# A change to a kernel

A Trainium2 kernel in Tile. Each change is traced through the code before it is run; then its result is given, and at the end why.

## The inputs

From the reference program:

~~~python
D_MODEL = 1024
BATCH = 1
SEQ = 1024
DEPTH = 1
SB_HEADS = 8
SB_HEAD_DIM = 64
SB_WIDTH = SB_HEADS * SB_HEAD_DIM
Q_BLOCK = 128
DN_HEADS = 4
DN_HEAD_DIM = 128
DN_WIDTH = DN_HEADS * DN_HEAD_DIM
CONV_K = 4
CHUNK = 64
N_EXPERTS = 16
N_GROUPS = 4
EXPERTS_PER_GROUP = N_EXPERTS // N_GROUPS
TOP_K = 2
D_EXPERT = 512
ROUTE_BLOCK = 128
DEEPNORM_ALPHA = (2 * DEPTH) ** 0.25
DEEPNORM_BETA = (8 * DEPTH) ** -0.25
LN_EPS = 1e-5
NORM_EPS = 1e-6
PROJ_SPLITS = (SB_WIDTH, SB_WIDTH, SB_WIDTH, DN_WIDTH, DN_WIDTH, DN_WIDTH, DN_WIDTH, DN_HEADS, DN_HEADS, D_MODEL, D_MODEL)
VALUE_COLS = (2, 5)
PROJ_WIDTH = sum(PROJ_SPLITS)
kernel_name = "stickbreak_gdn_gated_hybrid_moe"
_drawn_inputs = setup_inputs
def setup_inputs(seed: int = 0) -> dict:
    key = jax.random.key(seed)
    ks = jax.random.split(key, 20)
    f32 = jnp.float32
    L, D, E, F = DEPTH, D_MODEL, N_EXPERTS, D_EXPERT
    nrm = lambda k, shape: jax.random.normal(k, shape, f32)
    x = nrm(ks[0], (BATCH, SEQ, D))
    col_scale = jnp.concatenate([jnp.full((wd,), DEEPNORM_BETA if i in VALUE_COLS else 1.0, f32) for i, wd in enumerate(PROJ_SPLITS)])
    w_in = nrm(ks[1], (L, D, PROJ_WIDTH)) * (D ** -0.5) * col_scale
    conv_w = nrm(ks[2], (L, CONV_K, 3 * DN_WIDTH)) * (CONV_K ** -0.5)
    a_log = jnp.log(jax.random.uniform(ks[3], (L, DN_HEADS), f32, 1.0, 16.0))
    dt = jnp.exp(jax.random.uniform(ks[4], (L, DN_HEADS), f32, math.log(1e-3), math.log(1e-1)))
    dt_bias = dt + jnp.log(-jnp.expm1(-dt))
    onorm_g = 1.0 + 0.02 * nrm(ks[5], (L, DN_HEAD_DIM))
    w_br_a = nrm(ks[6], (L, SB_WIDTH, D)) * (SB_WIDTH ** -0.5) * DEEPNORM_BETA
    w_br_b = nrm(ks[7], (L, DN_WIDTH, D)) * (DN_WIDTH ** -0.5) * DEEPNORM_BETA
    w_o = nrm(ks[8], (L, D, D)) * (D ** -0.5) * DEEPNORM_BETA
    ln1_g = 1.0 + 0.02 * nrm(ks[9], (L, D))
    ln1_b = 0.01 * nrm(ks[10], (L, D))
    w_router = nrm(ks[11], (D, E)) * (D ** -0.5)
    router_bias = 0.01 * nrm(ks[12], (E,))
    w_gate = nrm(ks[13], (L, E, D, F)) * (D ** -0.5) * DEEPNORM_BETA
    w_up = nrm(ks[14], (L, E, D, F)) * (D ** -0.5) * DEEPNORM_BETA
    w_down = nrm(ks[15], (L, E, F, D)) * (F ** -0.5) * DEEPNORM_BETA
    ln2_g = 1.0 + 0.02 * nrm(ks[16], (L, D))
    ln2_b = 0.01 * nrm(ks[17], (L, D))
    return {"x": x, "w_in": w_in, "conv_w": conv_w, "a_log": a_log, "dt_bias": dt_bias, "onorm_g": onorm_g, "w_br_a": w_br_a, "w_br_b": w_br_b, "w_o": w_o, "ln1_g": ln1_g, "ln1_b": ln1_b, "w_router": w_router, "router_bias": router_bias, "w_gate": w_gate, "w_up": w_up, "w_down": w_down, "ln2_g": ln2_g, "ln2_b": ln2_b}
def setup_inputs(seed=0):
    import zlib
    import numpy as np
    out = dict(_drawn_inputs(seed))
    spreads = {}
    factors = {'onorm_g': 28.582, 'ln1_b': 4.713, 'router_bias': 3.047, 'ln2_g': 8.167, 'ln2_b': 16.442}
    for name, (base, spread) in spreads.items():
        noise = np.random.default_rng([zlib.crc32(name.encode()), seed]).standard_normal(out[name].shape)
        drawn = base * np.exp(spread * noise) if base else spread * noise
        out[name] = __import__('jax').numpy.asarray(drawn.astype(out[name].dtype))
    for name, factor in factors.items():
        out[name] = (out[name] * factor).astype(out[name].dtype)
    return out
~~~

## The kernel

This version passes the check below. Parts that the changes do not touch are left out, as marked.

~~~python
import math
from contextlib import ExitStack
import concourse.bass as bass
import concourse.tile as tile
from concourse import mybir
import concourse._compat as _compat
def _warn_once_fixed(msg, *args, **kwargs):
    kwargs.pop("level", None)
_compat.warn_once_per_call_stack = _warn_once_fixed
_compat.log.warn_once_per_call_stack = _warn_once_fixed
try:
    bass.log.warn_once_per_call_stack = _warn_once_fixed
except Exception:
    pass
FT = mybir.dt.float32
FR = mybir.dt.float32r
BF = mybir.dt.bfloat16
I32 = mybir.dt.int32
AF = mybir.ActivationFunctionType
OP = mybir.AluOpType
AX = mybir.AxisListType
P = 128
D = 1024
S = 1024
NB = S // P
KT = D // P
# ... lines 27 to 29 left out
NE = 16
FE = 512
# ... lines 32 to 40 left out
    for _, c in ap.ap[1:]:
# ... lines 42 to 71 left out
        for lst, wr in ((ins, False), (outs, True)):
# ... lines 73 to 77 left out
class Engine:
    def __init__(self, clk, name, real):
        self.clk, self.name, self.real = clk, name, real
    def __getattr__(self, op):
        fn = getattr(self.real, op)
        def call(*args, **kw):
            aps = [a for a in args if isinstance(a, bass.AP)]
            outs = [kw[k] for k in ("out", "accum_out") if isinstance(kw.get(k), bass.AP)]
            ins = [a for k, a in kw.items() if isinstance(a, bass.AP) and k not in ("out", "accum_out")]
# ... lines 87 to 95 left out
            if "dma" in op:
                cost = 128.0 * n * 4 / 330.0 + 150.0
                lat = LATI if kw.get("compute_op") is not None else LATD
                if eng == "G":
                    self.clk.eng["G"] = self.clk.eng.get("G", 0.0) + 1000.0
                eng = "D"
            elif eng == "T":
# ... lines 103 to 105 left out
                elif dt == FR:
                    cost = 0.427 * max(_free(o), 252)
                elif dt == FT:
# ... lines 109 to 111 left out
            elif eng == "V":
                fast = op in ("tensor_scalar", "tensor_copy", "memset")
                cost = 65.0 + n * (0.53 if fast else 1.05) * KV
            elif eng == "A":
# ... lines 116 to 127 left out
KA = 1.218
KP = 288.192
LATX = 83.495
LATD = 1873.998
LATI = 8000.0
NEW = 15
NER = 8
NM = 43
NL = 2
SPARE = 3
# ... lines 138 to 148 stand in the diff
DOWN = ((0, 0), (0, 1), (1, 0), (1, 1), (2, 0), (3, 0), (2, 1), (3, 1))
FILLS = (2, 1, 0, 2, 1, 0, 1, 0, 0, 1, 0, 1, 1, 1, 0, 1)
EARLY = 3
FIRSTF = (0, 0, 0, 2, 1, 0, 1, 1, 0, 1, 2, 1, 0, 1, 1, 1)
LA = 10
LB = 10
LC = 6
HOLD = 4
NH = 6
RES = 2
RESF = 3
def build(ctx, tc, x, w_in, conv_w, a_log, dt_bias, onorm_g, w_br_a, w_br_b, w_o, ln1_g, ln1_b,
          w_router, router_bias, w_gate, w_up, w_down, ln2_g, ln2_b, out, dbg=None, stop=None):
    nc = tc.nc
    clk = Clock()
    V, A, G, T, Q = (Engine(clk, n, e) for n, e in (("V", nc.vector), ("A", nc.scalar), ("G", nc.gpsimd),
                                                    ("T", nc.tensor), ("Q", nc.sync)))
    dbg = dbg or {}
    kp = ctx.enter_context(tc.tile_pool(name="consts", bufs=1))
    dp = ctx.enter_context(tc.tile_pool(name="dram", bufs=1, space=bass.MemoryType.DRAM))
    mp = ctx.enter_context(tc.tile_pool(name="slots", bufs=1, reuse_waits="tile"))
    few = ctx.enter_context(tc.tile_pool(name="few", bufs=3, reuse_waits="tile"))
    first = ExitStack()
    tp = first.enter_context(tc.tile_pool(name="small", bufs=3))
    pst = ExitStack()
    pool = {"ps": pst.enter_context(tc.tile_pool(name="psum", bufs=8, space=bass.MemoryType.PSUM))}
    class Slots:
        def __init__(self, pool, tag, width, count):
            self.width, self.open, self.base = width, [], {}
            self.add(pool, tag, count)
        def add(self, pool, tag, count):
            for i in range(count):
                place = [pool, f"{tag}{i}", None]
                self.open.append(place)
                self.get([P, self.width], place=place)
                place[2] = self.base.popitem()[1][1]
                self.open.append(place)
        def get(self, shape, dt=FT, name=None, place=None):
            place = place or min(self.open, key=lambda a: clk.ready(_span(a[2]), False))
            self.open.remove(place)
            pool, tag, _ = place
            t = pool.tile([P, self.width], dt, name=tag, tag=tag)
            _SAME[t.tensor.name] = tag
            v = t[:shape[0], :math.prod(shape[1:])]
            if len(shape) > 2:
                d = "abcd"[:len(shape) - 1]
                v = v.rearrange(f"p ({' '.join(d)}) -> p {' '.join(d)}", **dict(zip(d, shape[1:])))
            place[2] = t
            self.base[id(v)] = (place, v)
            return v
        def free(self, *views):
            for v in views:
                self.open.append(self.base.pop(id(v))[0])
    m4 = Slots(mp, "m", 1024, NM)
    m2 = Slots(mp, "h", 512, NH)
    new, drop = m4.get, m4.free
    def ps(shape, dt=FT, name="p", tag="ps"):
        return pool[tag].tile(shape, dt, name=name, tag=tag)
    def view(ap, off, dims):
        return bass.AP(tensor=ap.tensor, offset=ap.offset + off, ap=dims)
    def copy(o, i, scale=1.0):
        A.activation(o, i, AF.Copy, scale=scale)
    def lo_part(lo, src, hi):
        V.tensor_tensor(lo, src, hi.bitcast(FT), op=OP.subtract)
    def rsqrt_(o, src, n, mul, eps, post=None):
        t = tp.tile([P, n], FT, name="rs", tag="rs")
        V.tensor_scalar(t, src, mul, eps, op0=OP.mult, op1=OP.add)
# ... lines 216 to 218 left out
    def once(shape, dt=FT, name="c"):
        return tp.tile(list(shape), dt, name=name, tag=name, bufs=1)
    jp = new([P, P], I32, "jp")
    G.iota(jp, pattern=[[1, P]], base=0, channel_multiplier=-1)
    ident = kp.tile([P, P], FT, name="ident")
    V.tensor_scalar(ident, jp, 0.0, None, op0=OP.is_equal)
    uinc = once([P, P], name="uinc")
    V.tensor_scalar(uinc, jp, 0.0, None, op0=OP.is_ge)
    lstr = once([P, P], name="lstr")
    V.tensor_scalar(lstr, jp, 0.0, None, op0=OP.is_lt)
    ustr_b = kp.tile([P, P], BF, name="ustr_b")
    V.tensor_scalar(ustr_b, jp, 0.0, None, op0=OP.is_gt)
# ... lines 231 to 237 left out
    G.iota(pidx, pattern=[[0, 1]], base=0, channel_multiplier=1)
    cidx = new([P, P], I32, "cidx")
    G.iota(cidx, pattern=[[1, P]], base=0, channel_multiplier=0)
    lvl = []
    pbi = once([P, 4], I32, "pbi")
    pb = once([P, 4], name="pb")
# ... lines 244 to 255 left out
        V.tensor_tensor(m, m, uinc, op=OP.mult)
# ... lines 257 to 286 left out
    def need(k, halves=0):
        def short():
            j = busy[0]
            first_ = j is head[0] or urgent and not j[2]
            spare = 0 if first_ else RES if j[2] else RESF
# ... lines 292 to 296 left out
    def run_jobs(jobs, width, fillers=()):
        jobs = list(jobs)
        active = []
        fill = list(fillers)
# ... lines 301 to 345 left out
        def get(self, c0):
            if all(k != c0 for k, _ in self.ready):
                spare, self.spare = self.spare, 0
                for group in (self.order, self.raw):
                    for i, k in enumerate(group):
                        if (k if group is self.order else k[0]) == c0:
                            group.insert(0, group.pop(i))
                if all(k != c0 for k, _ in self.raw):
                    self.load()
                    self.raw.insert(0, self.raw.pop())
                self.split()
                self.spare = spare
            i = next(i for i, (k, _) in enumerate(self.ready) if k == c0)
            return self.ready.pop(i)[1]
# ... lines 360 to 375 left out
        T.matmul(pt, lh, rh, start=first, stop=False)
        T.matmul(pt, lh, rl, start=False, stop=False)
        T.matmul(pt, ll, rh, start=False, stop=last)
# ... lines 379 to 382 left out
        for half in range(2):
# ... lines 384 to 402 left out
    pt = ps([P, 48], name="pcw")
# ... lines 404 to 413 left out
    beta, g, egc, egd, last, negc = (sm(n) for n in ("beta", "g", "egc", "egd", "last", "negc"))
# ... lines 415 to 418 left out
        pt = ps([P, NB, 8], name="pba")
# ... lines 420 to 428 left out
        V.tensor_scalar(t1, t1, 1.0, None, op0=OP.add)
# ... lines 430 to 433 left out
        V.tensor_tensor(t1, t1, xa, op=OP.min)
        A.activation(t1, t1, AF.Exp)
        V.tensor_scalar(t2, t1, 2.0, None, op0=OP.add)
        V.reciprocal(t2, t2)
        V.tensor_tensor(t1, t1, t2, op=OP.mult)
        V.tensor_tensor(t2, t1, t1, op=OP.mult)
# ... lines 440 to 443 left out
        V.scalar_tensor_tensor(t3, t3, 2.0, t1, op0=OP.mult, op1=OP.mult)
        V.tensor_scalar(xa, xa, 0.0, None, op0=OP.max)
        V.tensor_tensor(t3, t3, xa, op=OP.add)
# ... lines 447 to 450 left out
        pt = ps([P, 3, HB * NB], name="pgc")
# ... lines 452 to 482 left out
        pt = ps([P, 4, P], name="pn")
# ... lines 484 to 492 left out
        for half in range(2):
# ... lines 494 to 508 left out
    def job_gdn(h):
# ... lines 510 to 529 left out
        for half in range(2):
            back(half, 0, kn)
            yield 0
        for half in range(2):
# ... lines 534 to 536 left out
        for half in range(2):
# ... lines 538 to 546 left out
        for half in range(2):
# ... lines 548 to 612 left out
        for li, m in enumerate(lvl):
            yield from need(1, 2)
            lt = new([P, NB, P], FT, "lt")
            V.tensor_tensor(lt, at, m[:, None, :].to_broadcast([P, NB, P]), op=OP.mult)
            yield R(X, lt)
            ys = []
            for half in range(2):
                py = ps([P, 4, P], name="py")
# ... lines 621 to 696 left out
        while h not in spilled:
# ... lines 698 to 707 left out
        for half in range(2):
# ... lines 709 to 769 left out
    def job_att(p):
# ... lines 771 to 774 left out
        def use_k(sl, pt):
            for i in range(2):
                src = pt[64 * i:64 * i + 64]
# ... lines 778 to 781 left out
        def use_q(sl, pt):
            for i in range(2):
                src = pt[64 * i:64 * i + 64]
# ... lines 785 to 792 left out
        units = [(i2, hd) for i2 in range(4) for hd in range(2)]
        am = {}
        def stage_a(u):
            i2, hd = u
            for tb in (2 * i2, 2 * i2 + 1):
# ... lines 798 to 810 left out
                G.affine_select(kt[:, n - P:n], kt[:, n - P:n], pattern=[[-1, P]], compare_op=OP.is_gt,
                                fill=1.0, base=0, channel_multiplier=1)
                G.affine_select(bt[:, n - P:n], bt[:, n - P:n], pattern=[[-1, P]], compare_op=OP.is_gt,
                                fill=0.0, base=0, channel_multiplier=1)
# ... lines 815 to 819 left out
        def stage_b(u):
# ... lines 821 to 829 left out
            def av(hi, lo, jp):
                vt = vst[hh, jp][:, :, hl, :]
                for part in (hi, lo):
                    for sb in range(2):
                        lst_ = jp == i2 and part is lo and sb == 1
                        if jp == i2 and sb == 1:
                            T.matmul(po[:, P:], vt[:, sb, :], part[:, 256:384], start=False, stop=lst_)
                        else:
                            T.matmul(po, vt[:, sb, :], part[:, 256 * sb:256 * sb + 256],
                                     start=(jp == 0 and part is hi and sb == 0), stop=lst_)
            for jp in range(i2 + 1):
                pt = ps([P, 512], name="paT")
                for sb in range(2):
                    s0 = (2 * jp + sb) * P
                    for tt in range(2):
# ... lines 845 to 850 left out
                        T.transpose(pt[:, o0:o0 + P], a[tt][:, s0:s0 + P], ident)
                w = 384 if jp == i2 else 512
                yield from need(0, 2)
                hi = m2.get([P, 512], FR, "ahi")
                lo = m2.get([P, 512], FR, "alo")
                copy(hi[:, :w], pt[:, :w])
                lo_part(lo[:, :w], pt[:, :w], hi[:, :w])
                yield 0
                if pend is not None:
                    yield R(pend[1])
                    av(*pend)
                    m2.free(*pend[:2])
# ... lines 863 to 867 left out
            m2.free(*pend[:2])
            t = tp.tile([P, 2 * P], FT, name="osum", tag="osum", bufs=2)
            r = slice(64 * hd, 64 * hd + 64)
            copy(t[r], po[64:])
            V.tensor_tensor(oa[r, 256 * i2:256 * i2 + 256], po[:64], t[r], op=OP.add)
            yield 0
        yield from stage_a(units[0])
        for i, u in enumerate(units):
            if i + 1 < len(units):
                yield from stage_a(units[i + 1])
# ... lines 878 to 880 left out
        drop(oa, *kh, *kl, *qs)
        if p % 2:
            drop(*(vst.pop((p // 2, b2)) for b2 in range(NB // 2)))
        if "oa" in dbg:
            Q.dma_start(dbg["oa"][p], oa)
    make = {"d": lambda i: job_decay(), "g": job_gdn, "v": job_v, "a": job_att}
    jobs = [make[j[0]](int(j[1])) for j in JOBS.split()]
    left = run_jobs(jobs, WIDTH, [[job_fill(), 0.0, False]])
    if stop == "att":
        return
# ... lines 891 to 897 stand in the diff
    rb, cw1, bw1 = (rc[:, i] for i in range(3))
    io16 = kp.tile([P, NE], FT, name="io16")
    ebase = kp.tile([1, NE], BF, name="ebase")
    pair = kp.tile([P, NB, 2, 2], FT, name="pair")
    ohs = kp.tile([P, NB + 1, NE], BF, name="ohs")
    cnt = kp.tile([1, NE], I32, name="cnt")
    gs8 = kp.tile([P, 2, 8], FT, name="gs8")
    oh0, slot0 = [], []
    tok2 = kp.tile([P, NB, 2], BF, name="tok2")
    ix0 = kp.tile([P, 2], I32, name="ix0")
    lnp = kp.tile([P, 2, KT], FT, name="lnp")
    def route_consts():
        Q.dma_start(wr, w_router.rearrange("(k p) e -> p k e", p=P))
        Q.dma_start(rb, view(router_bias, 0, [[0, P], [1, NE]]))
        for i, src in enumerate((ln1_g, ln1_b)):
            Q.dma_start(lnp[:, i, :], view(src, 0, [[1, P], [P, KT]]))
        G.iota(io16, pattern=[[1, NE]], base=0, channel_multiplier=0, allow_small_or_imprecise_dtypes=True)
        G.iota(ebase, pattern=[[S, NE]], base=0, channel_multiplier=0, allow_small_or_imprecise_dtypes=True)
        for j in range(2):
            G.iota(pair[:, :, j, 0], pattern=[[P, NB]], base=-S * j, channel_multiplier=1,
                   allow_small_or_imprecise_dtypes=True)
        oh0.append(m4.get([P, 1024]))
        oh0.append(oh0[0].bitcast(BF).rearrange("p (t s) -> p t s", t=NB))
        slot0.append(m2.get([P, 512]))
        G.iota(slot0[0][:, :2 * P], pattern=[[1, 2 * P]], base=-2 * S, channel_multiplier=0, allow_small_or_imprecise_dtypes=True)
        for t in range(NB):
            V.memset(tok2[:, t, 0:1], float(P * t - S))
        G.iota(tok2[:, :, 1], pattern=[[0, NB]], base=0, channel_multiplier=1, allow_small_or_imprecise_dtypes=True)
        V.memset(ohs[:, 0, :], 0.0)
        V.memset(gs8, -BIG)
        z = new([P, D], FT, "zero")
# ... lines 929 to 936 stand in the diff
            V.memset(li, 0.0)
            if j == 0:
                V.memset(li[:, :, 0], float(S))
            Q.dma_start(lst[j].rearrange("(p s) c -> p (s c)", p=P), li.rearrange("p s c -> p (s c)"))
            drop(li)
        wk = new([P, KT + 2, NE])
        t, cs = wk[:, :KT], wk[:, KT:]
        for dst, i in ((t, 1), (wr, 0)):
            V.tensor_tensor(dst, wr, lnp[:, i, :, None].to_broadcast([P, KT, NE]), op=OP.mult)
        for i, src in enumerate((wr, t)):
            V.tensor_reduce(cs[:, i], src.rearrange("p k e -> p e k"), axis=AX.X, op=OP.add)
        csum.append(wk)
    csum = []
    def route_sums():
        wk = csum.pop()
        pt = ps([P, 2, NE], name="pcs")
# ... lines 953 to 955 left out
    mg_d = dp.tile([KT, P, S], FT, name="mg_d")
# ... lines 957 to 969 left out
    def load_wo(k):
        raw = new([P, D], FT, "woraw")
# ... lines 972 to 978 left out
    def load_m(tb, k0=0, k1=KT):
        if tb not in mt:
            mt[tb] = new([P, KT, P]), new([P, KT, P], FR), new([P, KT, P], FR)
        Q.dma_start(mt[tb][0][:, k0:k1, :], view(mg_d, tb * P + k0 * P * S, [[S, P], [P * S, k1 - k0], [1, P]]))
    def split_m(tb, k0=0, k1=KT):
        raw, h, l = (t[:, k0:k1, :] for t in mt[tb])
        copy(h, raw)
# ... lines 986 to 988 left out
    def merge(d, sg):
# ... lines 990 to 994 left out
        for i in (1, 0):
            for half in range(2):
                sl = slice(512 * half, 512 * half + 512)
# ... lines 998 to 1028 left out
    def wo_half(tb, half, ks=range(KT)):
# ... lines 1030 to 1033 left out
    class Post:
# ... lines 1035 to 1038 left out
        def start(self):
            self.hx = m4.get([P, D])
            self.hT = m4.get([P, KT, P])
            self.sw = tp.tile([P, 8], FT, name="lnw", tag="lnw")
# ... lines 1043 to 1049 left out
        def stats(self):
            sw = self.sw
# ... lines 1052 to 1055 left out
        def turn(self, half, eng=None):
# ... lines 1057 to 1068 left out
        def choose(self):
            tb, w, sc, sw, rs, pl = self.tb, self.w, self.sc, self.sw, self.rs, self.pl
# ... lines 1071 to 1091 left out
            m1, m2, m3 = (w[:, 8, 4 * i:4 * i + 4] for i in range(3))
# ... lines 1093 to 1103 left out
            ix = tp.tile([P, 8], mybir.dt.uint32, name="ix", tag="ix")
# ... lines 1105 to 1125 left out
        def rank(self):
# ... lines 1127 to 1136 left out
            for j in range(2):
                V.scalar_tensor_tensor(jk, oh2[:, j], 1.0, ex, op0=OP.mult, op1=OP.mult,
                                       accum_out=sc[:, 24 + j:25 + j])
# ... lines 1140 to 1156 left out
            for j in range(2):
                V.scalar_tensor_tensor(jk, oh2[:, j], 1.0, pp_, op0=OP.mult, op1=OP.mult,
                                       accum_out=sc[:, 26 + j:27 + j])
# ... lines 1160 to 1195 left out
    while left and filling:
        next(left[0][0])
    ctx.enter_context(tc.manual_schedule())
    def late_fill(i, c0, acts):
        pair_ = w_fill.get(c0)
        h, l = (t.rearrange("p (k c) -> p k c", k=KT) for t in pair_)
        for half in range(2):
            sl = slice(half * 512, half * 512 + 512)
            pt = ps([P, 512], name="pj")
# ... lines 1205 to 1210 left out
            for _ in range(min(2, len(acts))):
                acts.pop(0)()
            t = m2.get([P, 512])
            copy(t, pt)
            A.dma_start(spill[i][:, sl], t)
            m2.free(t)
# ... lines 1217 to 1220 left out
    def act_split_o(i):
        oh[i], ol[i] = split_slot(oraw.pop(i))
    seq = (4, 5, 6, 7, 0, 1, 2, 3)
    acts = [w_mrg.load, lambda: first_g.extend(load_g(0)), w_mrg.load]
    for j, i in enumerate(seq):
        acts.append(lambda i=i: act_load_o(i))
# ... lines 1227 to 1231 left out
    acts += [lambda: [A.activation(t, t, AF.Sigmoid) for t in first_g], route_consts]
    for n, c0 in enumerate([c for c, _ in w_fill.ready + w_fill.raw] + w_fill.order):
# ... lines 1234 to 1236 left out
    tp = few
    late_pool = ctx.enter_context(tc.tile_pool(name="late", bufs=1, reuse_waits="tile"))
    m4.add(late_pool, "l", NL)
# ... lines 1240 to 1247 left out
    if stop == "merge":
        return
    for tb in range(2):
        load_m(tb, 7)
    for tb in range(2):
        split_m(tb, 7)
    for ks in (range(0, 7), (7,)):
        for tb in range(2):
            for half in range(2):
                wo_half(tb, half, ks)
# ... lines 1258 to 1268 stand in the diff
            if i < 8:
                fh, gu, kh = i // 4, (i // 2) % 2, i % 2
                q.dma_start(raw.rearrange("p (k c) -> p k c", k=4),
                            view(w_up if gu else w_gate, (e * D + 4 * kh * P) * FE + 256 * fh,
                                 [[FE, P], [P * FE, 4], [1, 256]]))
            else:
# ... lines 1275 to 1281 stand in the diff
            ehigh.append((k, h))
            epos[1] += 1
    def e_low():
        if ehigh:
            k, h = ehigh.pop(0)
            raw = eraw.pop(k)
            l = m4.get([P, 1024], FR)
            lo_part(l, raw, h)
            m4.free(raw)
# ... lines 1291 to 1296 stand in the diff
        e_ahead()
    g1 = bcast_row(ln1_g)
    b1 = bcast_row(ln1_b)
    def turns(*gens):
        gens = list(gens)
        while gens:
            for g in list(gens):
                if next(g, gens) is gens:
                    gens.remove(g)
                else:
                    yield
    def steps(gen, n=None):
        while n is None or n > 0:
            if next(gen, gen) is gen:
# ... lines 1311 to 1317 left out
    for tb in range(2):
        po[tb].start()
        for half in range(2):
# ... lines 1321 to 1323 left out
    for tb in range(2):
# ... lines 1325 to 1327 left out
    for tb in range(2, NB):
        cur, prev, late = po[tb], po[tb - 1], tb == NB - 1
        cur.start()
# ... lines 1331 to 1333 left out
        else:
            e_ahead()
        wo_half(tb, 0, range(3))
        if late:
# ... lines 1338 to 1343 left out
        cur.resid(0)
        if tb + 1 < NB:
            split_m(tb + 1)
        while normed:
            normed.pop(0).store(Q if late else A)
        if late:
# ... lines 1350 to 1392 left out
    xgs = [m4.get([P, D]) for _ in range(3)]
    for t in xgs:
        G.memset(t, 0.0)
    def gather(ix, t, src=None):
        G.indirect_dma_start(out=t, out_offset=None, in_=h_d if src is None else src,
                             in_offset=bass.IndirectOffsetOnAxis(ap=ix, axis=0),
                             bounds_check=S - 1, oob_is_err=False)
    e_ahead(12)
# ... lines 1401 to 1406 left out
    pz = [ps([P, 512], name="pz") for half in range(2)]
    for half in range(2):
        T.matmul(pz[half], ident, b1[:, 512 * half:512 * half + 512], start=True, stop=False)
    z.norm(0)
    dg = m2.get([P, P])
    copy(dg, ident, z.rs)
    ch = z.choose()
    for _ in range(4):
        next(ch)
    for half in range(2):
        sl = slice(512 * half, 512 * half + 512)
        T.matmul(pz[half], dg, z.hx[:, sl], start=False, stop=True)
        copy(z.hx[:, sl], pz[half])
    m2.free(dg)
    z.store(Q)
    while epos[1] < HIGHS:
# ... lines 1423 to 1425 left out
    m4.free(g1, b1, oh0[0])
    m2.free(slot0[0])
# ... lines 1428 to 1430 left out
    for t in ("pa", "pb"):
        pool[t] = ctx.enter_context(tc.tile_pool(name="psum_" + t, bufs=4, space=bass.MemoryType.PSUM))
    l2v = [m4.get([P, 1024]) for j in range(2)]
    l2 = [t[:NE, :6 * P].rearrange("e (s c) -> e s c", c=2) for t in l2v]
    for j in range(2):
        Q.dma_start(l2[j].rearrange("e s c -> e (s c)"), view(lst[j], 0, [[2 * S, NE], [1, 6 * P]]))
    both1 = late_pool.tile([P, KT, 3 * P // 2], FR, name="both1")
    xs = [[m4.get([P, KT, P], FR) for _ in range(2)], [both1[:, :, P // 2:], m4.get([P, KT, P], FR)]]
    def x_prep(blk, half, tag, t=None):
        h, l = (x_[:, 4 * half:4 * half + 4, :] for x_ in xs[blk])
        pt = ps([P, 4, P], name="pxe", tag=tag)
        for i in range(4):
            k = 4 * half + i
            T.transpose(pt[:, i, :], (xgs[blk] if t is None else t)[:, k * P:(k + 1) * P], ident)
        copy(h, pt)
# ... lines 1446 to 1451 stand in the diff
        hid, th, tl = m2.get([P, FE]), m2.get([P, 4, P], FR), m2.get([P, 4, P], FR)
        pu, py, used = {}, [], []
        def up(fh, i, half):
            if not i and not half:
                pu[fh] = ps([P, 2, 256], name="pgu", tag=tag)
            for k in range(4 * half, 4 * half + 4):
                wh, wl = (t[:, 256 * (k % 4):256 * (k % 4) + 256] for t in ew[e, 4 * fh + 2 * i + half])
                mm3(pu[fh][:, i, :], xh_[:, k, :], xl_[:, k, :], wh, wl, k == 0, k == KT - 1)
            if last:
                used.append((e, 4 * fh + 2 * i + half))
        def silu(fh):
            A.activation(hid[:, 256 * fh:256 * fh + 256], pu[fh][:, 0, :], AF.Silu)
        def gate(fh):
            sl = slice(256 * fh, 256 * fh + 256)
            V.tensor_tensor(hid[:, sl], hid[:, sl], pu[fh][:, 1, :], op=OP.mult)
        def tr(fh):
            pt = ps([P, 2, P], name="phd", tag=tag)
            for i in range(2):
                f = 2 * fh + i
                T.transpose(pt[:, i, :], hid[:, f * P:(f + 1) * P], ident)
            sl = slice(2 * fh, 2 * fh + 2)
            copy(th[:, sl, :], pt)
            lo_part(tl[:, sl, :], pt, th[:, sl, :])
        def down(f, half):
            if not f:
                py.append(ps([P, 512], name="pdn", tag=tag))
            sl = slice(512 * half, 512 * half + 512)
            wh, wl = ew[e, 8 + f]
            mm3(py[half], th[:, f, :], tl[:, f, :], wh[:, sl], wl[:, sl], f == 0, f == 3)
            if last and half:
                used.append((e, 8 + f))
        steps = [lambda j=j: up(j // 4, j // 2 % 2, j % 2) for j in range(8)]
# ... lines 1484 to 1492 stand in the diff
                yield
            for g in after.get(j, []):
                g()
            if j == pause:
                yield
            if j >= pause:
                while used:
                    m4.free(*ew.pop(used.pop(0)))
# ... lines 1501 to 1551 stand in the diff
        R = P // 2
        hid, ho = m2.get([R, FE]), m2.get([P, 4, 2, R], FR)
        pu, py = {}, []
        def twice(pt, st, wh, wl, first, last):
            T.matmul(pt, st, wh, start=first, stop=False)
            T.matmul(pt, st, wl, start=False, stop=last)
        def up(fh, i, half):
            if not half:
                pu[fh, i] = ps([P, 256], name="pgu", tag=tag)
            for k in range(4 * half, 4 * half + 4):
                wh, wl = (t[:, 256 * (k % 4):256 * (k % 4) + 256] for t in ew[e, 4 * fh + 2 * i + half])
                twice(pu[fh, i], both1[:, k, :P], wh, wl, k == 0, k == KT - 1)
        def both_parts(fh, i):
            sl = slice(256 * fh, 256 * fh + 256)
            t = m2.get([R, 256])
            copy(t, pu[fh, i][R:])
            V.tensor_tensor(t, t, pu[fh, i][:R], op=OP.add)
            if i == 0:
                A.activation(hid[:, sl], t, AF.Silu)
                V.tensor_scalar(hid[:, sl], hid[:, sl], wslot, None, op0=OP.mult)
            else:
                V.tensor_tensor(hid[:, sl], hid[:, sl], t, op=OP.mult)
            m2.free(t)
        def tr(fh):
            pt = ps([P, 2, R], name="phd", tag=tag)
            for i in range(2):
                f = 2 * fh + i
                T.transpose(pt[:, i, :], hid[:, f * P:(f + 1) * P], ident[:R, :R])
            sl = slice(2 * fh, 2 * fh + 2)
            copy(ho[:, sl, 0], pt)
            lo_part(ho[:, sl, 1], pt, ho[:, sl, 0])
        def down(f, half):
            if not f:
                py.append(ps([P, 512], name="pdn", tag=tag))
            sl = slice(512 * half, 512 * half + 512)
            wh, wl = ew[e, 8 + f]
            twice(py[half], ho[:, f].rearrange("p a b -> p (a b)"), wh[:, sl], wl[:, sl], f == 0, f == 3)
        for j in range(8):
            up(j // 4, j // 2 % 2, j % 2)
            if j % 2:
                both_parts(j // 4, j // 2 % 2)
            if j == 5:
                tr(0)
        for j, (f, half) in enumerate(DOWN):
            down(f, half)
            if j == 3:
                tr(1)
        ys = xgs[2]
        for half in range(2):
            t, sl = m2.get([R, 512]), slice(512 * half, 512 * half + 512)
            copy(t, py[half][R:])
            V.tensor_tensor(ys[:R, sl], t, py[half][:R], op=OP.add)
            m2.free(t)
        m2.free(hid, ho)
# ... lines 1606 to 1612 stand in the diff
    pt = []
    def lists():
        V.tensor_tensor(l2[0], l2[0], l2[1], op=OP.add)
        pt.append(ps([P, 2, 3, NE], name="pl2", tag="pb"))
        for j in range(2):
            for i in range(3):
                T.transpose(pt[0][:, j, i, :], l2[0][:, i * P:(i + 1) * P, j], ident[:NE, :NE])
        m4.free(*l2v)
    def listed():
        V.tensor_copy(idx, pt[0][:, 0])
        copy(wsl, pt[0][:, 1])
    start = {"H": e_high, "L": e_low, "U": lambda: next(begun), "R": lambda: e_ahead(NER, A), "S": lists, "I": listed}
    start.update({c: lambda n=n: x_prep(n // 2, n % 2, "pa" if n < 2 else "pb") for n, c in enumerate("ABCD")})
    counts = []
    def skip_hint(c, least, label):
        tc.mark_branch_hint_location(label, hint=c > least, engines=[mybir.EngineType.PE])
    def count0():
        counts.append(nc.values_load(cnt[:, 0:1], min_val=0, max_val=S))
        skip_hint(counts[0], P, "more0")
    start["N"] = count0
    for c in START:
        start[c]()
    for tb in range(NB - 2, NB):
        po[tb].keep()
    for tb in range(NB - 2, NB):
# ... lines 1638 to 1644 stand in the diff
            tb = len(ts)
            ts.append(m4.get([P, D]))
            Q.dma_start(ts[tb], acc_d[tb * P:(tb + 1) * P, :])
    def place(i):
        G.indirect_dma_start(out=out[0], out_offset=bass.IndirectOffsetOnAxis(ap=idx[:, 0, NE - 2 + i:NE - 1 + i], axis=0),
                             in_=lt[i], in_offset=None, bounds_check=S - 1, oob_is_err=False)
    def norm_rows():
# ... lines 1652 to 1671 stand in the diff
                yield
            for early in ((True, False) if n <= NB + 1 else (False, True)):
                if one and early:
                    t, sw = one
                    rsqrt_(sw[:, 4:5], sw[:, 3:4], 1, 1.0 / D, LN_EPS)
                    V.scalar_tensor_tensor(t, t, sw[:, 2:3], g2b2[0], op0=OP.add, op1=OP.mult)
                    yield
                if two and not early:
                    t, sw = two
                    V.scalar_tensor_tensor(t, t, sw[:, 4:5], g2b2[1], op0=OP.mult, op1=OP.add)
# ... lines 1682 to 1705 stand in the diff
                half_block(e, idx[:P // 2, 1, col], wsl[:P // 2, 1, col], "pb")
            with tc.If(c > 3 * P // 2, label=f"whole{e}"):
                skip_hint(c, 2 * P, f"twice{e}")
                gather(idx[:, 2, col], xgs[2])
                expert_block(e, 1, idx[:, 1, col], wsl[:, 1, col], "pb")
                with tc.If(c > 2 * P, label=f"twice{e}"):
                    skip_hint(c, 3 * P, f"many{e}")
                    for half in range(2):
                        x_prep(1, half, "pb", xgs[2])
# ... lines 1715 to 1743 stand in the diff
        'w_router', 'router_bias', 'w_gate', 'w_up', 'w_down', 'ln2_g', 'ln2_b']
def kernel(**inputs):
    import numpy as np
    import concourse.bacc as bacc
    from concourse.bass_utils import run_bass_kernel_spmd
    nc = bacc.Bacc("TRN2", target_bir_lowering=False, num_devices=1)
    arrays, args = {}, []
    for name in _INS:
        a = np.ascontiguousarray(inputs[name])
        arrays[f"in_{name}_dram"] = a
        args.append(nc.dram_tensor(f"in_{name}_dram", a.shape, mybir.dt.from_np(a.dtype),
                                   kind="ExternalInput").ap())
    args.append(nc.dram_tensor("out_0_dram", (1, S, D), FT, kind="ExternalOutput").ap())
# ... lines 1757 to 1761 left out
~~~

## The check

Each version is built for the chip and then run in the instruction-level simulator with its race detector on. The run must end, and the outputs must be finite and agree with the reference within bounds. A version can fail by a data race, a semaphore race, a deadlock, NaN or inf, wrong values, a read of memory that it has not written, or a refusal by the build. The simulator fills memory that was never written with NaN and refuses most reads of bytes that still belong to an earlier tile. Tile gives a tile its slot at its first write; tiles of one tag take their slots in the order in which the code first writes them, while other ready work may be reordered; a deadlock over slots is found when the kernel is built.

## Change 1, to the kernel above

~~~diff
--- before.py
+++ after.py
@@ -138,11 +138,11 @@
 LEAD = 1
 XAT = 6
 VLAT = 113.241
-LATE = 8
 HIGHS = 8
 START = 'LLLLABHUHNLUHLUHLLUSRCLIDLLUL'
-LASTF = (1, 2, 1, 0, 2, 0, 1, 0, 1, 1, 1, 1, 1, 0, 0, 0)
-TAIL = (1, 2, 1, 2, 2, 1, 2, 1, 2, 1, 1, 1, 1, 1, 1, 1)
+TAIL = ((0,) * 12 + (1, 1, 1, 1), (2, 2, 2, 2, 2, 2, 1, 2, 1, 1, 1, 1, 1, 1, 1, 1))
+PAUSE = 3
+FETCH = 5
 TR0 = 5
 TR = 2
 TURN = (2, 3, 4, 5)
@@ -891,7 +891,6 @@
     lst = [dp.tile([NE * S, 2], FT, name=f"lst{j}") for j in range(2)]
     h_d = dp.tile([S + JUNK, D], FT, name="h_d")
     acc_d = dp.tile([S + JUNK, D], FT, name="acc_d")
-    add_d = dp.tile([S, D], FT, name="add_d")
     BIG = 1.0e30
     wr = kp.tile([P, KT, NE], FT, name="wr_")
     rc = kp.tile([P, 3, NE], FT, name="rc")
@@ -929,8 +928,6 @@
         V.memset(z, 0.0)
         Q.dma_start(h_d[S:, :], z)
         Q.dma_start(acc_d[S:, :], z)
-        for tb in range(NB):
-            Q.dma_start(add_d[tb * P:(tb + 1) * P, :], z)
         drop(z)
         for j in range(2):
             li = new([P, P, 2], FT, "linit")
@@ -1258,11 +1255,12 @@
     ew = {}
     eraw = {}
     todo = [(e, i) for e in range(NE) for i in range(12)]
+    parted = 12 * (NE - 1)
     epos = [0, 0]
     ehigh = []
     held = []
-    def e_ahead(limit=NER, q=Q):
-        while epos[0] < len(todo) and epos[0] - epos[1] < limit and len(m4.open) > SPARE:
+    def e_ahead(limit=NER, q=Q, spare=SPARE):
+        while epos[0] < len(todo) and epos[0] - epos[1] < limit and len(m4.open) > spare:
             e, i = todo[epos[0]]
             epos[0] += 1
             raw = m4.get([P, 1024])
@@ -1275,7 +1273,7 @@
                 q.dma_start(raw, w_down[0, e, (i - 8) * P:(i - 7) * P, :])
             eraw[e, i] = raw
     def e_high():
-        if epos[1] < len(todo):
+        if epos[1] < parted:
             k = todo[epos[1]]
             h = m4.get([P, 1024], FR)
             copy(h, eraw[k])
@@ -1291,6 +1289,11 @@
             ew[k] = (h, l)
             while held and held[0][0] <= epos[1]:
                 m4.free(held.pop(0)[1])
+    def e_plain():
+        while epos[0] < len(todo):
+            e_ahead(12, spare=0)
+        for i in range(12):
+            ew[NE - 1, i] = (eraw.pop((NE - 1, i)),)
     def e_split():
         e_high()
         e_low()
@@ -1446,6 +1449,12 @@
         lo_part(l, pt, h)
         if blk and t is None:
             G.tensor_copy(both1[:, 4 * half:4 * half + 4, :P // 2], l[:, :, :P // 2])
+    def plain_prep(x_, t, half, tag):
+        pt = ps([P, 4, P], name="pxe", tag=tag)
+        for i in range(4):
+            k = 4 * half + i
+            T.transpose(pt[:, i, :], t[:, k * P:(k + 1) * P], ident)
+        copy(x_[:, 4 * half:4 * half + 4, :], pt)
     def expert_steps(e, blk, ix, wslot, tag, fill=None, pause=-1):
         xh_, xl_ = xs[blk]
         last = fill is not None
@@ -1484,9 +1493,12 @@
         steps += [lambda f=f, half=half: down(f, half) for f, half in DOWN]
         after = {3: [lambda: silu(0), lambda: gate(0)], TR0: [lambda: tr(0)], 7: [lambda: silu(1), lambda: gate(1)],
                  8 + TR: [lambda: tr(1)]}
-        if last and e + 1 < NE:
+        if last and e + 1 < NE - 1:
             for n, j in enumerate(TURN):
                 after.setdefault(8 + j, []).append(lambda n=n: x_prep(1 - n // 2, n % 2, tag))
+        elif last:
+            for n, j in enumerate(TURN[:2]):
+                after.setdefault(8 + j, []).append(lambda n=n: plain_prep(x15[0], xgs[0], n, tag))
         for j, f in enumerate(steps):
             f()
             if j <= pause:
@@ -1501,51 +1513,63 @@
             if last:
                 for _ in range(fills(e)[j]):
                     fill()
-            if last and e == NE - 2 and j == LATE:
-                lt.append(m4.get([P, D]))
-                gather(ix, lt[0], acc_d)
-                g2b2.extend(m4.get([P, D]) for _ in range(2))
-                for t, src in zip(g2b2, (ln2_g, ln2_b)):
-                    Q.dma_start(t, view(src, 0, [[0, P], [1, D]]))
-            if last and e == NE - 1:
-                if j == LATE:
-                    lt.extend(m4.get([P, D]) for _ in range(2))
-                    gather(ix, lt[1], acc_d)
-                    gather(ix, lt[2], add_d)
-                if j == LATE + 4:
-                    V.tensor_tensor(lt[1], lt[1], lt[2], op=OP.add)
-                    m4.free(lt[2])
+            if last and e == NE - 2:
+                if j == 2:
+                    g2b2.extend(m4.get([P, D]) for _ in range(2))
+                    for t, src in zip(g2b2, (ln2_g, ln2_b)):
+                        Q.dma_start(t, view(src, 0, [[0, P], [1, D]]))
                 if j == 7:
                     m4.free(*xs[0])
-                more_rows()
-                for _ in range(TAIL[j]):
+                if j > pause:
+                    more_rows()
+                for _ in range(TAIL[0][j]):
                     next(tail, None)
         m2.free(hid, th, tl)
-        def with_sums(t, sums):
-            for half in range(2):
-                sl = slice(512 * half, 512 * half + 512)
-                V.scalar_tensor_tensor(t[:, sl], py[half], wslot, t[:, sl], op0=OP.mult, op1=OP.add,
-                                       accum_out=sums[:, half:half + 1])
-        if last and e == NE - 1:
-            with_sums(lt[1], lw[1])
-            return
-        if last and e == NE - 2:
-            def rest():
-                ys = m4.get([P, D])
-                for half in range(2):
-                    A.activation(ys[:, 512 * half:512 * half + 512], py[half], AF.Copy, scale=wslot)
-                with_sums(lt[0], lw[0])
-                G.indirect_dma_start(out=add_d, out_offset=bass.IndirectOffsetOnAxis(ap=ix, axis=0),
-                                     in_=ys, in_offset=None, bounds_check=S - 1, oob_is_err=False)
-                m4.free(ys)
-            after_more.append(rest)
-            return
         ys = m4.get([P, D])
         for half in range(2):
             A.activation(ys[:, 512 * half:512 * half + 512], py[half], AF.Copy, scale=wslot)
         G.indirect_dma_start(out=acc_d, out_offset=bass.IndirectOffsetOnAxis(ap=ix, axis=0),
                              in_=ys, in_offset=None, compute_op=OP.add, bounds_check=S - 1, oob_is_err=False)
-        held.append((epos[1] + HOLD, ys))
+        if e < NE - 2:
+            held.append((epos[1] + HOLD, ys))
+        else:
+            m4.free(ys)
+    def plain_steps(e, x_, ix, wslot, tag, py):
+        hid, th = m2.get([P, FE]), m2.get([P, 4, P])
+        pu = {}
+        def up(fh, i, half):
+            if not i and not half:
+                pu[fh] = ps([P, 2, 256], name="pgu", tag=tag)
+            for k in range(4 * half, 4 * half + 4):
+                w = ew[e, 4 * fh + 2 * i + half][0][:, 256 * (k % 4):256 * (k % 4) + 256]
+                T.matmul(pu[fh][:, i, :], x_[:, k, :], w, start=k == 0, stop=k == KT - 1)
+        def gated(fh):
+            sl = slice(256 * fh, 256 * fh + 256)
+            A.activation(hid[:, sl], pu[fh][:, 0, :], AF.Silu)
+            V.tensor_tensor(hid[:, sl], hid[:, sl], pu[fh][:, 1, :], op=OP.mult)
+        def tr(fh):
+            pt = ps([P, 2, P], name="phd", tag=tag)
+            for i in range(2):
+                f = 2 * fh + i
+                T.transpose(pt[:, i, :], hid[:, f * P:(f + 1) * P], ident)
+            copy(th[:, 2 * fh:2 * fh + 2, :], pt)
+        def down(f, half):
+            if not f:
+                py.append(ps([P, 512], name="pdn", tag=tag))
+            T.matmul(py[half], th[:, f, :], ew[e, 8 + f][0][:, 512 * half:512 * half + 512], start=f == 0, stop=f == 3)
+        for j in range(8):
+            up(j // 4, j // 2 % 2, j % 2)
+            if j % 4 == 3:
+                gated(j // 4)
+            if j == TR0:
+                tr(0)
+            yield j
+        for j, (f, half) in enumerate(DOWN):
+            down(f, half)
+            if j == TR:
+                tr(1)
+            yield 8 + j
+        m2.free(hid, th)
     def expert_block(*args):
         steps(expert_steps(*args))
     def half_block(e, ix, wslot, tag):
@@ -1606,7 +1630,7 @@
         G.indirect_dma_start(out=acc_d, out_offset=bass.IndirectOffsetOnAxis(ap=ix, axis=0),
                              in_=ys[:R], in_offset=None, compute_op=OP.add, bounds_check=S - 1, oob_is_err=False)
     def fills(e):
-        return FIRSTF if e == 0 else LASTF if e == NE - 2 else FILLS
+        return FIRSTF if e == 0 else (0,) * 16 if e == NE - 2 else FILLS
     idx = kp.tile([P, 3, NE], I32, name="idx")
     wsl = kp.tile([P, 3, NE], FT, name="wsl")
     begun = expert_steps(0, 0, idx[:, 0, 0:1], wsl[:, 0, 0:1], "pa", e_split, EARLY)
@@ -1638,7 +1662,7 @@
         po[tb].kept()
     for blk in range(2):
         gather(idx[:, blk, 1:2], xgs[blk])
-    ts, lt, g2b2, after_more = [], [], [], []
+    ts, lt, g2b2, x15 = [], [], [], []
     lw = [kp.tile([P, 8], FT, name=f"lsw{i}") for i in range(2)]
     def more_rows():
         while len(ts) < NB and len(m4.open) > 4:
@@ -1652,20 +1676,19 @@
         while len(m4.open) < 2:
             yield
         junk, sws = m4.get([P, D]), m2.get([P, NB, 8])
-        units = [None] + list(range(NB)) + [None]
+        units = list(range(NB)) + [None, None]
         one = two = None
         for n in range(NB + 4):
             cur = None
             if n < NB + 2:
                 tb = units[n]
-                if tb is None:
-                    i = int(n > 0)
-                    t, sw = cur = lt[i], lw[i]
+                if n == NB + 1:
+                    t, sw = cur = lt[1], lw[1]
                     V.tensor_scalar(sw[:, 2:3], sw[:, 0:1], sw[:, 1:2], -1.0 / D, op0=OP.add, op1=OP.mult)
                 else:
-                    while len(ts) <= tb:
+                    while len(ts if n < NB else lt) <= (tb or 0):
                         yield
-                    t, sw = cur = ts[tb], sws[:, tb, :]
+                    t, sw = cur = (ts[tb], sws[:, tb, :]) if n < NB else (lt[0], lw[0])
                     A.activation(junk, t, AF.Copy, accum_out=sw[:, 0:1])
                     V.tensor_scalar(sw[:, 2:3], sw[:, 0:1], -1.0 / D, None, op0=OP.mult)
                 A.activation(junk, t, AF.Square, bias=sw[:, 2:3], accum_out=sw[:, 3:4])
@@ -1682,24 +1705,48 @@
                     tb = units[n - 2]
                     if tb is not None:
                         Q.dma_start(out[0, tb * P:(tb + 1) * P, :], t)
-                    if tb == NB - 1:
-                        place(0)
-                    if tb is None and n > 2:
-                        place(1)
+                    else:
+                        place(n - 2 - NB)
             one, two = cur, one
             yield
         m4.free(junk)
     tail = norm_rows()
-    for e in range(NE):
+    def other_rows():
+        c, e = counts[NE - 1], NE - 1
+        x_ = xgs[1].rearrange("p (k r) -> p k r", k=KT)
+        with tc.If(c > P, label=f"more{e}"):
+            with tc.For_i(1, (c + (P - 1)) // P, 1) as b:
+                li, w = listed_rows(e, b)
+                gather(li, xgs[2])
+                for half in range(2):
+                    plain_prep(x_, xgs[2], half, "pb")
+                py = []
+                for _ in plain_steps(e, x_, li, w, "pb", py):
+                    pass
+                for half in range(2):
+                    A.activation(xgs[2][:, 512 * half:512 * half + 512], py[half], AF.Copy, scale=w)
+                G.indirect_dma_start(out=acc_d, out_offset=bass.IndirectOffsetOnAxis(ap=li, axis=0),
+                                     in_=xgs[2], in_offset=None, compute_op=OP.add, bounds_check=S - 1, oob_is_err=False)
+    def listed_rows(e, b):
+        lp = [tp.tile([P, 2], FT, name=f"lp{j}", tag=f"lp{j}", bufs=1) for j in range(2)]
+        for j in range(2):
+            Q.dma_start(lp[j], lst[j][bass.ds(e * S + b * P, P), :])
+        V.tensor_tensor(lp[0], lp[0], lp[1], op=OP.add)
+        li = tp.tile([P, 1], I32, name="li", tag="li", bufs=1)
+        V.tensor_copy(li, lp[0][:, 0:1])
+        return li, lp[0][:, 1:2]
+    for e in range(NE - 1):
         col = slice(e, e + 1)
         if e + 1 < NE:
             counts.append(nc.values_load(cnt[:, e + 1:e + 2], min_val=0, max_val=S))
         c = counts[e]
         def fill():
-            if e + 1 < NE:
-                e_split()
-        for _ in range(12 - sum(fills(e))):
-            fill()
+            e_split()
+        if e < NE - 2:
+            for _ in range(12 - sum(fills(e))):
+                fill()
+        while e == NE - 2 and held:
+            m4.free(held.pop(0)[1])
         with tc.If(c > P, label=f"more{e}"):
             skip_hint(c, 3 * P // 2, f"whole{e}")
             with tc.If(c < 3 * P // 2 + 1, label=f"half{e}"):
@@ -1715,29 +1762,41 @@
                     expert_block(e, 1, idx[:, 2, col], wsl[:, 2, col], "pb")
                     with tc.If(c > 3 * P, label=f"many{e}"):
                         with tc.For_i(3, (c + (P - 1)) // P, 1) as b:
-                            lp = [tp.tile([P, 2], FT, name=f"lp{j}", tag=f"lp{j}", bufs=1) for j in range(2)]
-                            for j in range(2):
-                                Q.dma_start(lp[j], lst[j][bass.ds(e * S + b * P, P), :])
-                            V.tensor_tensor(lp[0], lp[0], lp[1], op=OP.add)
-                            li = tp.tile([P, 1], I32, name="li", tag="li", bufs=1)
-                            V.tensor_copy(li, lp[0][:, 0:1])
+                            li, w = listed_rows(e, b)
                             gather(li, xgs[2])
                             for half in range(2):
                                 x_prep(1, half, "pb", xgs[2])
-                            expert_block(e, 1, li, lp[0][:, 1:2], "pb")
-        if e == NE - 1:
-            m4.free(*xgs, xs[1][1])
-            more_rows()
-            for f in after_more:
-                f()
+                            expert_block(e, 1, li, w, "pb")
+        late = e == NE - 2
         if e:
-            begun = expert_steps(e, 0, idx[:, 0, col], wsl[:, 0, col], "pa", fill)
-        if e + 1 < NE:
-            skip_hint(counts[e + 1], P, f"more{e + 1}")
+            begun = expert_steps(e, 0, idx[:, 0, col], wsl[:, 0, col], "pa", fill, PAUSE if late else -1)
+        skip_hint(counts[e + 1], P, f"more{e + 1}")
+        if late:
+            m4.free(xs[1][1])
+            x15.append(m4.get([P, KT, P]))
+            for _ in range(PAUSE + 2):
+                next(begun)
+            other_rows()
+            m4.free(xgs[1], xgs[2])
         steps(begun)
         if e + 2 < NE:
-            for blk in range(2):
+            for blk in range(1 if e + 2 == NE - 1 else 2):
                 gather(idx[:, blk, e + 2:e + 3], xgs[blk])
+        if e + 2 == NE - 1:
+            e_plain()
+    m4.free(xgs[0])
+    col, py = slice(NE - 1, NE), []
+    for j in plain_steps(NE - 1, x15[0], idx[:, 0, col], wsl[:, 0, col], "pa", py):
+        if j == FETCH:
+            lt.extend(m4.get([P, D]) for _ in range(2))
+            for i, t in enumerate(lt):
+                gather(idx[:, 0, NE - 2 + i:NE - 1 + i], t, acc_d)
+        for _ in range(TAIL[1][j]):
+            next(tail, None)
+    for half in range(2):
+        sl = slice(512 * half, 512 * half + 512)
+        V.scalar_tensor_tensor(lt[1][:, sl], py[half], wsl[:, 0, col], lt[1][:, sl], op0=OP.mult, op1=OP.add,
+                               accum_out=lw[1][:, half:half + 1])
     for _ in tail:
         pass
 _INS = ['x', 'w_in', 'conv_w', 'a_log', 'dt_bias', 'onorm_g', 'w_br_a', 'w_br_b', 'w_o', 'ln1_g', 'ln1_b',
~~~

### Trace

1. The hunks in order.
- Constants: `LATE` and `LASTF` go, `TAIL` becomes two tuples, and `PAUSE = 3`, `FETCH = 5` are new.
- `add_d` and its zeroing go.
- `parted = 180`. `e_ahead` gets `spare`, `e_high` stops at 180, and `e_plain` keeps expert 15's weights raw in `ew`.
- `plain_prep` is new (PSUM tile, copy to an fp32 tile).
- `expert_steps`: turns change for expert 14. `g2b2`, `more_rows` and `TAIL[0]` run there, and its output goes by accumulate into `acc_d`.
- `plain_steps` is new (`m2` slots `hid`, `th`; PSUM tags `pa`/`pb`).
- `fills(14)` is all zero.
- `norm_rows`: units are eight row blocks, then `lt[0]`, then `lt[1]`.
- `other_rows`, `listed_rows`, the shortened expert loop and the final plain expert loop with `TAIL[1]`.

2. Removed `add_d`: does a token listed by both experts 14 and 15 keep both parts? Expert 14's first block is now accumulated into `acc_d`. At `j == FETCH` both `lt` tiles are gathered from `acc_d`, so the DRAM dependency puts them after that accumulate. `lt[1]` gets expert 15 added, and `place(1)` follows `place(0)`, overwriting the shared rows. The values close.

3. `e_plain`: can its build loop spin? Each earlier expert splits 12, so after expert 13 `epos[1]` stands at 180 = `parted`, if the unprinted start leaves expert 0 finished as its lists do. Then `epos[0]` runs to 192 under limit 12. Visible slots out of 43 + 2 = 45: expert 14's pairs 24, raw 12, `xs` 3, `xgs` 3, one held `ys`, together 43. It fits by the visible holders.

4. Expert 14's pause. Yields come after j = 0, 1, 2, 3 and again at `j == pause`: five, equal to `PAUSE + 2`. At that point `silu(0)` and `gate(0)` are issued. Slots: 24 + 12 + 2 + 3 + 1 (`x15`) + 2 (`g2b2`) = 44 of 45. `m2`: three from the paused expert plus two from `plain_steps`, 5 of 6. Both close on visible counts.

5. `more_rows` is called only inside expert 14 for j above 3. Does it load all eight row blocks? After `m4.free(xgs[1], xgs[2])` 42 are in use. At j = 3 four pairs are freed (34), at j = 4 one more (32), giving 13 open. Loading while more than 4 are open allows nine, so all eight load at j = 4. The branch for rows past 128 of experts 14 and 15 is issued earlier. The missing first blocks are covered by `place`.

6. `plain_steps` operands. `x15`, `th` and the raw weights are all fp32, `copy` is on ScalarE out of PSUM, and T writes PSUM. `pu[fh]` is 2 x 256 fp32, one bank. Group i = 0 ends before i = 1 starts, so the start clearing the bank's bits, as the Trainium skill's PSUM page states, hurts nothing. Tag `pb` of four slots: pxe, pxe, pgu0, pgu1, phd0, py0, py1, phd1, with pgu0 read by `gated(0)` at j = 3, phd0 copied at j = 5 and pgu1 read at j = 7. Closed.

7. The tail: `lw[1]` columns 0 and 1 are written only by
`V.scalar_tensor_tensor(... accum_out=lw[1][:, half:half + 1])`
after the whole plain loop. They are read at n = NB + 1 = 9 by
`V.tensor_scalar(sw[:, 2:3], sw[:, 0:1], sw[:, 1:2], ...)`.
Can `next(tail)` reach n = 9 inside the loop? Nothing in the generator waits for those sums; only `len(m4.open)` and the lengths of `ts` and `lt` stall it.

8. Yields per unit. One stands after the Square activation, one in `if one and early`, one at the end of the iteration; the `two` part has none. For n = 0 `one` is None: 2. For n = 1 to 8: 3 each, 24. So yield 26 ends n = 8, and call 27 runs the beginning of n = 9.

9. Calls made. `TAIL[0]` is `(0,) * 12 + (1, 1, 1, 1)`: 4, in expert 14 at j = 12 to 15. `TAIL[1]` is six 2s (12), 1, 2 and eight 1s: 12 + 1 + 2 + 8 = 23 over 16 entries. The sum is 27.
The old `TAIL` summed to 21 and stayed below the 26 yields that precede n = 9, which agrees with the passing code.

10. Does a stall eat one call? The first wait, `while len(m4.open) < 2`, meets about five or more open slots at j = 12. For n < 8, `ts` already holds eight. n = 8 begins with call 24; `lt` was filled at j = 5, before the calls at that j. By j = 5 only 4 + 10 = 14 calls had been made. No stall uses a call.

11. So call 27 falls at j = 15 of the plain loop. By hand: calls after e14 4, after j = 5 16, j = 6 17, j = 7 19, then one each for j = 8 to 15, reaching 27 at j = 15. It issues the `tensor_scalar` on `lw[1][:, 0:1]` and `[:, 1:2]`, then the Square on `lt[1]`, all ahead of the two accumulating instructions. `lw` comes from `kp`, and no printed line writes those columns before. A dependency tracker orders a read against earlier writes in program order, and here there is none. The section runs under `manual_schedule`, but either way the program order itself has the read first.

12. Weighing. Slot counts, PSUM rings, routing overlap and the pause all close on the printed lines. The tail count does not: 27 calls against 26 safe ones puts a read of never-written statistics before their producer, on every schedule. Had it been permitted, NaN and layer norm statistics without expert 15 would follow. The forecast is a refused read of memory that nothing has written.

Verdict before the run: it reads memory that it has not written, or goes out of bounds (chance of passing: 8 in 100).

### Result

The version read memory that it had not written, or went out of bounds.

~~~text
RuntimeError: Attempt to read data for sbuf tensor lsw1_9836 (id: 1256) accessed memory that's uninitialized
~~~

## Trying a fix

Step 11 found it. `lsw1_9836` is `lw[1]`, and call 27 of `tail` reads its two sums before the accumulating instructions write them. A repair must leave at most 26 calls before those writes; the surplus is one entry of the new `TAIL[1]`.

~~~diff
--- before.py
+++ after.py
@@ -141,5 +141,5 @@
 HIGHS = 8
 START = 'LLLLABHUHNLUHLUHLLUSRCLIDLLUL'
-TAIL = ((0,) * 12 + (1, 1, 1, 1), (2, 2, 2, 2, 2, 2, 1, 2, 1, 1, 1, 1, 1, 1, 1, 1))
+TAIL = ((0,) * 12 + (1, 1, 1, 1), (2, 2, 2, 2, 2, 2, 1, 2, 1, 1, 1, 1, 1, 1, 1, 0))
 PAUSE = 3
 FETCH = 5
~~~

`TAIL[1]` now sums to 22, so 26 calls end exactly at the yield that closes n = 8. The unit of `lt[1]` starts in `for _ in tail`, after both halves have written their sums. No slot or tile is added. The remaining risk is a fault that the early stop hid: a race between the `acc_d` gathers and accumulates, or wrong rows from the two `place` calls. The printed order speaks against both. Chance of passing: 85 in 100.

The patched version passed the check.

The pass confirms that the count was the only obstacle in this check; it does not cover other inputs, and the patched version was not run on a chip. The patch cures the order: with `TAIL[1]` summing to 22, the 26 calls end before n = 9. It gives up only the call that came too early; the pause and the moved work stay. The bound remains a hand count, with no stall condition behind it. The limit of 26 calls binds only while that is so: a stall before n = 9 that lasts until the sums are issued would also be a repair, whatever the count.

## Why change 1 failed

The deciding rule is that Tile makes a read wait only for writes that the program issues ahead of it, so the generator must not enter n = 9 before the sums. In the passing kernel `TAIL` summed to 21, and n = 9 was reached only in `for _ in tail`, after `with_sums(lt[1], lw[1])`. A chip would take the mean from stale bytes and the squares from `lt[1]` without expert 15's part (not run).

The trace in hindsight. The forecast was right. Steps 7 to 11 decided it, and their counts hold when redone. The slot counts 43, 44 and 32 of 45 also recount. Step 3 rested partly on unprinted lines about where `epos[1]` stands. The patched version keeps the overlap of experts 14 and 15, the pause and the slot use, and passes, so those doubts close for the simulator on these inputs.

To carry over. When work is moved between generators advanced by hand-written call counts, sum the new counts against the yields before each read whose producer is issued outside the generator, and look for a stall condition there.
